# Two-layer modulated transformer backbone with gated FFNs, convolution and attention

A Trainium2 kernel in Tile, and a series of changes to it. Each change is traced through the code, then its result is given.

Each of the two layers runs a gated feed-forward block, a mixing block and a second feed-forward block over up to 768 token columns held in eight `xt` tiles. In `ffn`, `Combos` builds block operands from the token halves, each hidden unit `Up` takes seven block products on TensorE into PSUM banks (a head does the first two for four units), and ScalarE and VectorE scale, gate and split the results for the `down` products. Weights come in by `nc.sync` DMA into small rings (`raw`, `rawd`), are split into high and low parts in the rings `w` and `wd`, and are refilled as products consume them. The generator `ada` computes modulation columns a few steps at a time, paced by `tick` inside the feed-forward loop. Dependencies between tiles order the engines, while slot counts per tag and the order of the code decide when a tile can be written.

## The inputs

The reference program's inputs, by name, type and shape:

~~~text
x: float32 [1, 512, 1024]
c: float32 [1, 1024]
ctx: float32 [1, 256, 1024]
c_ctx: float32 [1024]
w_ada: float32 [2, 1024, 9216]
b_ada: float32 [2, 9216]
g_norm: float32 [2, 3, 1024]
w_ffn_in: float32 [2, 2, 1024, 5632]
w_ffn_out: float32 [2, 2, 2816, 1024]
w_in: float32 [2, 1024, 2080]
w_out: float32 [2, 1024, 1024]
w_dw: float32 [2, 31, 256]
b_dw: float32 [2, 256]
conv_norm_g: float32 [2, 256]
conv_norm_b: float32 [2, 256]
w_gla_gate: float32 [2, 2, 16, 128]
b_gla_gate: float32 [2, 2, 128]
gla_norm_g: float32 [2, 4, 64]
q_norm_g: float32 [2, 64]
k_norm_g: float32 [2, 64]
~~~

## The kernel

This version passes the check below. Parts that the changes do not touch are left out, as marked.

~~~python
import collections
import itertools
from contextlib import ExitStack
import concourse.bass as bass
import concourse.tile as tile
from concourse import mybir
from concourse._compat import with_exitstack
F32 = mybir.dt.float32
F32R = mybir.dt.float32r
I32 = mybir.dt.int32
AF = mybir.ActivationFunctionType
ALU = mybir.AluOpType
AX = mybir.AxisListType
PSUM = bass.MemoryType.PSUM
P = 128
D = 1024
KT = D // P
NX = 512
NCT = 256
T = NX + NCT
DEPTH = 2
FT = 22
N_MOD = 9
CONV_K = 31
EPS = 1e-6
TOKW = 416
O_BADA = 0
O_GN = 72
O_WDW = O_GN + 24
O_BDW = O_WDW + 62
O_CNG = O_BDW + 2
O_CNB = O_CNG + 2
O_GLG = O_CNB + 2
O_QN = O_GLG + 2
O_KN = O_QN + 1
CSTS = O_KN + 1
O_WG = CSTS
CSTW = O_WG + 256
G_ID = 0
G_CEN = 128
G_HM = 256
G_SEL = 260
G_UM = 262
G_ONE = 390
G_SEV = 391
GLBS = 394
G_UF = 394
G_UB = G_UF + 128
G_SF = G_UF + 256
G_SB = G_UF + 384
G_COS = G_UF + 512
G_SIN = G_COS + 512
GLBW = G_SIN + 512
SEGX = (0, NX)
SEGC = (NX, NCT)
SLOTS = {"a": 4, "b": 4, "c": 2, "d": 6, "A": 8, "E": 5, "F": 4, "v": 1, "q": 2, "m": 4}
HOLD = 2
ORDER = ['k001k1coos2oo2r', 'k101ock0o2323soro']
PD = [0, 1, 0, 1, 2, 2, 2, 2]
GN = [13, 16, 18, 19, 22, 24]
PC = [0, 1, 0, 1, 1, 1, 1, 0]
TAPS = 16
TP = 0
CP = 6
NS = [1, 4, 5]
APS = 0
FS = [2, 2]
FP = 1
FN = 2
FSTEP = 1
AM = 0
LA = 2
HEADS = 4
RAW = 4
RING = 5
DRAW = 2
DRING = 3
@with_exitstack
def backbone_kernel(ctx: ExitStack, tc: tile.TileContext, xT_d, cT_d, wada_d, w1_d, w2_d, wt_d, wk_d, wo_d,
                    cst_d, glb_d, out_d):
    nc = tc.nc
    const = ctx.enter_context(tc.tile_pool(name="const", bufs=1))
    wp = ctx.enter_context(tc.tile_pool(name="wp", bufs=1))
    sp = ctx.enter_context(tc.tile_pool(name="sp", bufs=1))
    sm = ctx.enter_context(tc.tile_pool(name="sm", bufs=4))
    big = ctx.enter_context(tc.tile_pool(name="big", bufs=2, space=PSUM))
    sml = ctx.enter_context(tc.tile_pool(name="sml", bufs=2, space=PSUM))
    park = ctx.enter_context(tc.tile_pool(name="park", bufs=1, space=bass.MemoryType.DRAM))
    glb = const.tile([P, GLBS], F32, name="glb")
    cst = [const.tile([P, CSTS], F32, name=f"cst{l}") for l in range(DEPTH)]
    mods = [const.tile([P, 2, N_MOD * KT], F32, name=f"mods{l}") for l in range(DEPTH)]
    gs = [const.tile([P, 2, 3 * KT], F32, name=f"gs{l}") for l in range(DEPTH)]
    spad = const.tile([P, 2 * KT + 30], F32, name="spad")
# ... lines 94 to 101 left out
    def slot(tag, name, shape=(P, T), dt=F32):
        return sp.tile(list(shape), dt, tag=tag, name=name, bufs=SLOTS[tag[0]])
    def htiles(g, name, n=T):
        hh = [slot(("aaaacddd"[k]) + g, f"{name}h{k}", (P, n), F32R) for k in range(KT)]
        hl = [slot(("bbbbcddd"[k]) + g, f"{name}l{k}", (P, n), F32R) for k in range(KT)]
        return hh, hl
    def bigt(name):
        return big.tile([P, 1024], F32, tag="big", name=name)
    def smlt(name, shape=(P, 512), tag="sml"):
        return sml.tile(list(shape), F32, tag=tag, name=name, bufs=2 if tag == "sml" else 1)
    def load(src, n=1024):
        r = wp.tile([P, 1024], F32, tag="raw", name="raw", bufs=RAW)
        nc.sync.dma_start(out=r[:, :n], in_=src)
        return r
    def load_half(src):
        r = wp.tile([P, 512], F32, tag="rawd", name="rawd", bufs=DRAW)
        nc.sync.dma_start(out=r[:, :src.shape[1]], in_=src)
        return r
    def unit(src, tag="w"):
        n = src.shape[1]
        w = wp.tile([P, 2, 512], F32R, tag=tag, name=tag, bufs=RING if tag == "w" else DRING)
        split(w[:, 0, :n], w[:, 1, :n], src)
        return w[:, 0], w[:, 1]
    def load_split(src, n=512):
        r = load(src, 2 * n)
        u = [unit(r[:, i * n:(i + 1) * n], ("w", "wd")[i]) for i in range(2)]
        return lambda k: tuple(v[:, k % 4 * P:(k % 4 + 1) * P] for v in u[k // 4])
    def split(hi, lo, src):
        nc.scalar.copy(out=hi, in_=src)
        nc.vector.tensor_tensor(out=lo, in0=src, in1=hi.bitcast(F32), op=ALU.subtract)
    def rsqrt(v, n):
        y = sm.tile([P, 12], F32, tag="rsq_y", name="rsq_y")[:, :n]
        nv = sm.tile([P, 12], F32, tag="rsq_n", name="rsq_n")[:, :n]
        a = sm.tile([P, 12], F32, tag="rsq_a", name="rsq_a")[:, :n]
        nc.vector.tensor_scalar(out=y.bitcast(I32), in0=v.bitcast(I32), scalar1=1, scalar2=None,
                                op0=ALU.logical_shift_right)
        nc.vector.tensor_scalar(out=nv, in0=v, scalar1=-0.5, scalar2=None, op0=ALU.mult)
        nc.vector.tensor_scalar(out=y.bitcast(I32), in0=y.bitcast(I32), scalar1=-1.0,
                                scalar2=float(0x5F3759DF), op0=ALU.mult, op1=ALU.add)
        for _ in range(3):
            nc.vector.tensor_tensor(out=a, in0=y, in1=y, op=ALU.mult)
            nc.vector.tensor_tensor(out=a, in0=a, in1=nv, op=ALU.mult)
            nc.vector.scalar_tensor_tensor(out=y, in0=a, scalar=1.5, in1=y, op0=ALU.add, op1=ALU.mult)
        return y
    def ada_out(l, m, ks, nv, src):
        n = len(ks)
        c = m * KT + ks[0]
        for v in range(nv):
# ... lines 150 to 155 left out
            elif m in (2, 8):
                nc.vector.tensor_scalar(out=d, in0=d, scalar1=0.5, scalar2=None, op0=ALU.mult)
    def ada(l, todo):
        work = [(m, half, b) for m in todo for half in range(2) for b in range(2)]
        def fetch(m, half, b):
            rs = [slot("m", "adaw", (P, 512)) for _ in range(4)]
            for k, r in enumerate(rs):
                nc.sync.dma_start(out=r, in_=wada_d[l, m, 4 * b + k, :, half * 512:(half + 1) * 512])
            return rs
        nxt = fetch(*work[0])
        yield
        for i, (m, half, b) in enumerate(work):
            nv = 1 if l == DEPTH - 1 and m >= 5 else 2
            if b == 0:
                ps = smlt("adaps", tag="ao")
            for k, r in enumerate(nxt):
                nc.tensor.matmul(out=ps[32 * k:32 * k + 32, :], lhsT=spad[:, 2 * (4 * b + k):][:, :32], rhs=r, start=b == 0,
                                 stop=b == 1, skip_group_check=True, tile_position=(0, 32 * k))
            if i + 1 < len(work) and b == 0:
                nxt = fetch(*work[i + 1])
            if b == 1:
                a = slot("q", "adasb", (P, 512))
                nc.scalar.copy(out=a, in_=ps)
                if i + 1 < len(work):
                    nxt = fetch(*work[i + 1])
                yield
                ps = smlt("adapt", tag="ao")
                for s in range(4):
                    nc.tensor.matmul(out=ps[:, 2 * s:2 * s + 2], lhsT=a[:, s * P:(s + 1) * P], rhs=sev,
                                     start=True, stop=True, skip_group_check=True)
                ada_out(l, m, range(4 * half, 4 * half + 4), nv, lambda v: ps[:, v:8:2])
            yield
    def ada_first(l):
        cT = slot("c2", "cT", (P, KT, 2))
        nc.sync.dma_start(out=cT, in_=cT_d)
        nc.sync.dma_start(out=cst[l], in_=cst_d[l][:, :CSTS])
        nc.sync.dma_start(out=glb[:, :P], in_=glb_d[:, :P])
        nc.sync.dma_start(out=glb[:, G_ONE:], in_=glb_d[:, G_ONE:GLBS])
        nc.scalar.activation(out=sc, in_=cT, func=AF.Silu)
        nc.vector.memset(spad[:, 2 * KT:], 0.0)
        tags = iter(["a2"] * 4 + ["b2"] * 4 + ["d2"] * 6 + ["a1"] * 4 + ["b1"] * 4 + ["d1"] * 6 + ["E"] * 4)
        for half in range(2):
            for m in (1, 0):
                tag = "pj" if m > half else "ao"
                ps = smlt("adaps", tag=tag)
                for b in range(2):
                    rs = [slot(next(tags), "adaw", (P, 512)) for _ in range(4)]
                    for k, r in enumerate(rs):
                        nc.sync.dma_start(out=r, in_=wada_d[l, m, 4 * b + k, :, half * 512:(half + 1) * 512])
                    for k, r in enumerate(rs):
                        nc.tensor.matmul(out=ps[32 * k:32 * k + 32, :], lhsT=spad[:, 2 * (4 * b + k):][:, :32], rhs=r,
                                         start=b == 0, stop=b == 1, skip_group_check=True, tile_position=(0, 32 * k))
                a = slot("q", "adasb", (P, 512))
                nc.scalar.copy(out=a, in_=ps)
                ps = smlt("adapt", tag=tag)
                for s in range(4):
                    nc.tensor.matmul(out=ps[:, 2 * s:2 * s + 2], lhsT=a[:, s * P:(s + 1) * P], rhs=sev,
                                     start=True, stop=True, skip_group_check=True)
                ada_out(l, m, range(4 * half, 4 * half + 4), 2, lambda v: ps[:, v:8:2])
            yield
    def chain(*gens):
        for g in gens:
            yield from g
    def advance(gen, n=1):
        for _ in range(n):
            if next(gen, StopIteration) is StopIteration:
                return
    xt = [None] * KT
    class Stats:
        def __init__(self):
            self.acc = {}
            self.last = {}
            self.n = collections.Counter()
        def square(self, seg, k):
            t0, n = seg
            self.n[t0] += 1
            if self.n[t0] == 1:
                self.acc[t0] = slot("m", "acc", (P, 512))
                nc.scalar.activation(out=self.acc[t0][:, :n], in_=xt[k][:, t0:t0 + n], func=AF.Square)
                return False
            s = slot("m", "sq", (P, 512))
            nc.scalar.activation(out=s[:, :n], in_=xt[k][:, t0:t0 + n], func=AF.Square)
            if self.n[t0] < KT:
                nc.gpsimd.tensor_tensor(out=self.acc[t0][:, :n], in0=self.acc[t0][:, :n], in1=s[:, :n], op=ALU.add)
                return False
            self.last[t0] = s
            return True
        def spread(self, seg, st=None):
            t0, n = seg
            nt = n // P
            srcs = [self.acc[t0][:, :n], self.last[t0][:, :n]]
            if st is None:
                st = bigt("st")
                self.rb = rb = st[:, 512:1024]
            else:
                self.rb, st = st[:, :n], st[:, n:]
                rb = self.rb
            for i, src in enumerate(srcs):
                for t in range(nt):
                    nc.tensor.matmul(out=st[:, t:t + 1], lhsT=src[:, t * P:(t + 1) * P], rhs=ones,
                                     start=(i == 0 and t == 0), stop=(i == len(srcs) - 1 and t == nt - 1), skip_group_check=True)
            var = sm.tile([P, 4], F32, tag="var", name="var")
            nc.vector.tensor_scalar(out=var[:, :nt], in0=st[:, :nt], scalar1=1.0 / D, scalar2=EPS,
                                    op0=ALU.mult, op1=ALU.add)
            r = rsqrt(var[:, :nt], nt)
            yield
            for t in range(nt):
                nc.tensor.transpose(out=rb[:, t * P:(t + 1) * P], in_=r[:, t:t + 1].to_broadcast([P, P]),
                                    identity=ident)
            yield
    class Norm(Stats):
        def __init__(self, l, j, g):
            super().__init__()
            self.l, self.j, self.g = l, j, g
            self.hh = None
            self.pending = iter(())
        def feed(self, seg, k, j):
            done = self.square(seg, k)
            if seg == SEGX:
                advance(self.pending, PD[j])
            if done:
                advance(self.pending, KT)
                self.pending = self.finish(seg)
                if seg == SEGX:
                    advance(self.pending, KT + 2)
        def finish(self, seg):
# ... lines 282 to 288 left out
            for k in range(KT):
                a = slot("F", "nrm")
                hi, lo = self.hh[k][:, t0:t0 + n], self.hl[k][:, t0:t0 + n]
                shift = mods[l][:, v, 3 * j * KT + k:3 * j * KT + k + 1]
                nc.vector.scalar_tensor_tensor(out=a[:, :n], in0=xt[k][:, t0:t0 + n],
                                               scalar=gs[l][:, v, j * KT + k:j * KT + k + 1], in1=rb[:, :n],
                                               op0=ALU.mult, op1=ALU.mult)
                nc.scalar.activation(out=hi, in_=a[:, :n], func=AF.Identity, bias=shift)
                nc.vector.scalar_tensor_tensor(out=lo, in0=a[:, :n], scalar=shift, in1=hi.bitcast(F32), op0=ALU.add,
                                               op1=ALU.subtract)
                yield
    class Combos(Stats):
        TAGS = {"b": ["a2"] * 4 + ["b2"] * 4, "13": ["d2"] * 4 + ["c1"] * 2 + ["d1"] * 2, "24": ["a1"] * 4 + ["b1"] * 4,
                "22": ["d1"] * 4}
        def __init__(self, l, j, nh, room, apart=False):
            super().__init__()
            self.apart = apart
            self.l, self.j, self.nh, self.w = l, j, nh, nh + 2
            self.r = slot("v", "rinv", (P, 2, self.w))
            nc.gpsimd.memset(self.r[:, :, nh:], 1.0)
            self.factor = [self.factors(0)]
            self.x = {n: [None] * 4 for n in ("11", "21", "22", "T1", "T2", "T3", "T4")}
            self.b, self.room = {}, ("F", room)
            self.have = collections.Counter()
            self.steps = 0
            self.todo = []
        def half(self, h):
            return (h * self.nh, self.nh)
        def parts(self, h):
            a, b = h * self.nh, (h + 1) * self.nh
            return [(t, n, v) for t, n, v in ((a, min(b, NX) - a, 0), (max(a, NX), b - max(a, NX), 1)) if n > 0]
        def feed(self, h, k, j):
            if self.square(self.half(h), k) and h == 0:
                self.later(2, lambda: advance(self.factor[0]))
                self.later(5, lambda: advance(self.factor[0], 2))
            l, nh = self.l, self.nh
            i, p = divmod(k, 4)
            if (h, p) not in self.b:
                self.b[h, p] = slot(self.room[h], f"h{h}", (P, 2, self.w))
            a = self.b[h, p]
            for t, n, v in self.parts(h):
                o = t - h * nh
                nc.scalar.activation(out=a[:, i, o:o + n], in_=xt[k][:, t:t + n], func=AF.Copy,
                                     scale=gs[l][:, v, self.j * KT + k:self.j * KT + k + 1])
            c = 3 * self.j * KT + k
            nc.scalar.copy(out=a[:, i, nh:], in_=mods[l][:, v, c:c + 1].to_broadcast([P, 2]))
            self.have[h, p] += 1
            if self.apart and h == 0:
                if i == 0:
                    self.x["11"][p], self.x["21"][p] = zip(*[[v[:, e] for e in range(2)] for v in (
                        slot(t, "xb" + c, (P, 2, self.w), F32R) for t, c in zip(self.TAGS["b"][2 * p:], "hl"))])
                split(*self.x[("11", "21")[i]][p], a[:, i])
            elif self.have[h, p] == 2:
                self.combine(h, p)
            self.step()
        def later(self, n, act):
            self.todo.append((self.steps + n, act))
        def step(self):
            self.steps += 1
            due = [t for t in self.todo if t[0] < self.steps]
            self.todo = [t for t in self.todo if t[0] >= self.steps]
            for _, act in sorted(due, key=lambda t: t[0]):
                act()
        def factors(self, h, st=None):
            yield from self.spread(self.half(h), st)
            nc.scalar.copy(out=self.r[:, h, :self.nh], in_=self.rb[:, :self.nh])
            yield
        def pair(self, lag, name, src, tags, names, p):
            shape = (P, len(names), self.w)
            made = []
            def high():
                made.extend(slot(t, name + "hl"[i], shape, F32R) for i, t in enumerate(tags))
                nc.scalar.copy(out=made[0], in_=src)
                for e, n in enumerate(names):
                    self.x[n][p] = made[0][:, e], made[1][:, e]
            def low():
                nc.vector.tensor_tensor(out=made[1], in0=src, in1=made[0].bitcast(F32), op=ALU.subtract)
            self.later(lag, high)
            self.later(lag + 1, low)
        def combine(self, h, p):
            a = self.b[h, p]
# ... lines 370 to 385 left out
        def single(self, lag, a, p):
            made = []
            def high():
                made.append(slot(self.TAGS["22"][p], "x22", (P, 2, self.w), F32R))
                nc.scalar.copy(out=made[0][:, 0], in_=a[:, 1])
                self.x["22"][p] = made[0][:, 0], made[0][:, 1]
            def low():
                nc.vector.tensor_tensor(out=made[0][:, 1], in0=a[:, 1], in1=made[0][:, 0].bitcast(F32),
                                        op=ALU.subtract)
            self.later(lag, high)
            self.later(lag + 1, low)
    def mm3(outs, w, m, segs, first, last):
        for o, (t0, n) in zip(outs, segs):
            nc.tensor.matmul(out=o, lhsT=w[0], rhs=m[0][:, t0:t0 + n], start=first, stop=False)
# ... lines 400 to 411 left out
    def plan():
# ... lines 413 to 415 left out
        late = []
        def add(f, r):
            seq.append(("p", f, r))
            seq.extend(late)
            late.clear()
# ... lines 421 to 438 left out
    PLAN = plan()
    class Feed:
        def __init__(self, l, i):
            self.units = collections.deque()
            self.free = 0
            self.early = True
            self.src = self.ups(l, i)
            self.dunits = collections.deque()
            self.dsrc = self.downs(l, i)
            self.dearly = True
        def fill(self, n):
            if self.early:
                self.early = False
                next(self.src)
            for _ in range(n):
                u = next(self.src, None)
                if u is None:
                    self.free += 1
                else:
                    self.units.append(u)
        def dfill(self, n):
            if self.dearly:
                self.dearly = False
                next(self.dsrc)
            for _ in range(n):
                u = next(self.dsrc, None)
                if u is not None:
                    self.dunits.append(u)
        def get(self, n):
            return [self.units.popleft() for _ in range(n)]
        def dget(self, n):
            return [self.dunits.popleft() for _ in range(n)]
        def downs(self, l, i):
            lo, hi = slice(0, 512), slice(512, 1024)
            groups = [(fs, c) for n in range(FT // 2 - 2) for fs in [(2 * n, 2 * n + 1)] for c in (lo, hi)]
            groups = [(f, c) for fs, c in groups for f in fs] + [(f, lo) for f in range(FT - 4, FT - 1)]
            load = lambda n: load_half(w2_d[l, i, groups[n][0], :, groups[n][1]])
            r = [load(n) for n in range(DRAW)]
            yield
            for n in range(len(groups)):
                u = unit(r.pop(0), "wd")
                for m in ([], [2, 3])[n] if n < 2 else [n + DRAW]:
                    if m < len(groups):
                        r.append(load(m))
                yield u
        def ups(self, l, i):
            lo, hi = slice(0, 512), slice(512, 1024)
            pool = lambda out, a, b, op=ALU.subtract: nc.gpsimd.tensor_tensor(out=out, in0=a, in1=b, op=op)
            raws, s1 = {}, {}
            loads = [("h", f) for f in range(HEADS)] + [("u", f) for f in range(FT)]
            made = itertools.count()
            def stage(n):
                while len(raws) <= n and len(raws) < len(loads):
                    kind, f = loads[len(raws)]
                    raws[kind, f] = [load(w1_d[l, i, f])] + ([load(w1_d[l, i, FT + f])] if kind == "u" else [])
            def sums(f):
                if f >= FT or f in s1:
                    return
                ra, ru = raws["u", f]
                s1[f] = slot("q", "s1", (P, 512))
                pool(s1[f], ru[:, lo], ru[:, hi], ALU.add)
                pool(ru[:, lo], ra[:, lo], ru[:, lo])
                if f < HEADS:
# ... lines 502 to 516 left out
            for item in PLAN:
# ... lines 518 to 529 left out
                elif item[0] == "p":
# ... lines 531 to 535 left out
                    if r == 4 and f % 2 == 1 and f + 2 == FT - 1:
                        stage(HEADS + f + 1)
                        sums(f + 1)
                    elif r == 4 and f > 1 and f + 1 < FT:
                        sums(f + 1)
            rs = []
            for n, (f, c) in enumerate([(FT - 1, lo)] + [(f, hi) for f in range(FT - 4, FT)]):
                rs.append(load(w2_d[l, i, f, :, c], 512))
                if n:
                    yield unit(rs.pop(0)[:, :512])
            yield unit(rs.pop(0)[:, :512])
    ends_of = {}
    def ffn(l, i, cb, segs, fill, after, feed, nxt, between=None):
        j = 2 * i
        nh, wd = cb.nh, cb.w
        x = cb.x
        rf = [cb.r[:, h] for h in range(2)]
        n1 = [(a - nh, n, v) for a, n, v in cb.parts(1)]
        ends = ends_of[l, i]
        held = [0]
        def release(n):
            feed.fill(held[0])
            held[0] = n
        def prod(o, b, start, post=None):
            (hi, lo), = feed.get(1)
            for p in range(4):
                ws = slice(p * P, (p + 1) * P)
                for e, (w, m) in enumerate(((hi, b[p][0]), (hi, b[p][1]), (lo, b[p][0]))):
                    nc.tensor.matmul(out=o, lhsT=w[:, ws], rhs=m, start=start and p == 0 and e == 0,
                                     stop=p == 3 and e == 2, skip_group_check=True)
            if post is not None:
                post()
            release(1)
        add = lambda out, a, b: nc.vector.tensor_tensor(out=out, in0=a, in1=b, op=ALU.add)
        mul = lambda out, a, b: nc.vector.tensor_tensor(out=out, in0=a, in1=b, op=ALU.mult)
        silu = lambda a, bias: nc.scalar.activation(out=a, in_=a, func=AF.Silu, bias=bias)
        gate = lambda u, bias, v: nc.vector.scalar_tensor_tensor(out=u, in0=u, scalar=bias, in1=v, op0=ALU.add,
                                                                 op1=ALU.mult)
        steps = 2 + 6 * fill[1]
        early = 7 if (l, i) == (0, 0) else 0
        ticks = [0, 0]
        def tick():
            ticks[0] += 1
            n, first = ticks[0], 2 * HEADS + 8
            if n <= first:
                n = max(early * n // first, ticks[1])
            else:
                n = min(steps, early + (steps - early) * (n - first) // 190)
            advance(fill[0], n - ticks[1])
            ticks[1] = n
        class Up:
            def __init__(self, f, e, banks):
                self.f, self.banks = f, banks
                self.y = slot("F", "upy", (P, 2, wd))
                self.z = slot("F", "upz", (P, 2, wd))
                self.own = e is None
                self.v0 = self.y[:, 0] if e is None else e[:, 1]
                if e is not None:
                    nc.scalar.copy(out=banks[0], in_=e[:, 0])
            def product(self, r):
                a, b, c, d = self.banks
                y, z, v0 = self.y, self.z, self.v0
                o, name = ((a, "11"), (b, "21"), (d, "T1"), (a, "T2"), (a, "T3"), (c, "22"), (a, "T4"))[r]
                prod(o, x[name], r in (0, 2))
                if r == 0:
                    nc.scalar.copy(out=b, in_=a)
                elif r == 1:
                    mul(v0, b, rf[0])
                elif r == 2:
                    nc.scalar.copy(out=z[:, 1], in_=d)
                    if b is not None and self.own:
                        silu(v0[:, :nh], v0[:, nh:nh + 1])
                elif r == 3:
                    add(c, a, z[:, 1])
                elif r == 4:
                    add(z[:, 1], a, z[:, 1])
                    mul(z[:, 1], z[:, 1], rf[1])
                elif r == 5:
                    mul(y[:, 1], c, rf[1])
                else:
                    for t, n, v in n1:
                        silu(y[:, 1, t:t + n], (y[:, 1] if v else v0)[:, nh:nh + 1])
                    mul(z[:, 0], a, rf[0])
                    gate(z[:, 0, :nh], z[:, 0, nh:nh + 1], v0[:, :nh])
                    for t, n, v in n1:
                        gate(z[:, 1, t:t + n], z[:, v, nh:nh + 1], y[:, 1, t:t + n])
            def pair(self):
                t = ("E", "c2", "E", "d2")[self.f % 4]
                gh = slot(t, "gh", (P, 2, nh), F32R)
                gl = slot(t, "gl", (P, 2, nh), F32R)
                split(gh, gl, self.z[:, :, :nh])
                return tuple(v.rearrange("p a n -> p (a n)") for v in (gh, gl))
        def down_part(o, w, g, d, seg, qs):
            ds = slice(d % 4 * P, (d % 4 + 1) * P)
            for q in qs:
                mm3([o[:, :seg[1]]], (w[q][0][:, ds], w[q][1][:, ds]), g[q], [seg], q == 0, q == len(w) - 1)
        def down_seg(w, g, d, seg, tag):
            o = smlt("dn", tag=tag)
            down_part(o, w, g, d, seg, range(len(w)))
            add_gated(l, 3 * j + 2, d, seg, o)
        flip = itertools.cycle(["sml", "pj", "sml"])
        w = [None]
        def down(g, d):
# ... lines 639 to 642 left out
            if d % 4 == 3:
                feed.dfill(2)
        def tail(g):
            release(0)
            w = [feed.dget(3) + feed.get(1), feed.get(4)]
            for e, seg in enumerate(ends):
                for n, d in enumerate(range(KT) if e == 0 else (4, 5, 0, 6, 1, 7, 2, 3)):
                    if e == 0 and d == 0:
                        o = [smlt("dn", tag=t) for t in ("sml", "pj")]
                        for v in range(2):
                            down_part(o[v], w[0], g, v, seg, (0, 1))
                    if e == 0 and d < 2:
                        down_part(o[d], w[0], g, d, seg, (2, 3))
                        add_gated(l, 3 * j + 2, d, seg, o[d])
                    else:
                        down_seg(w[d // 4], g, d, seg, ("sml", "pj", "sml", "ao")[d % 4])
                    if nxt is not None and e == 1 and n == 2:
                        nxt.dfill(0)
                        nxt.fill(0)
                    if nxt is not None and e == 1 and n in (5, 6):
                        nxt.fill(2 if n == 5 else RING - 2)
                    after(seg, d, n)
        with tc.manual_schedule():
            head = {}
            t0 = bigt("up")
            for f in range(HEADS):
                o = t0[:, :wd] if f == 3 else smlt("up", tag=("sml", "sml", "pj")[f])[:, :wd]
                e = slot(("c2", "c2", "d2", "d2")[f], "head", (P, 2, wd))
                head[f] = e, o
                prod(o, x["11"], True)
                nc.scalar.copy(out=e[:, 0], in_=o)
                if between is not None:
                    continue
                if f == 2:
                    advance(cb.factor[0], 3)
                elif f == 3:
                    t1 = bigt("up")
                    cb.factor.append(cb.factors(1, t1[:, :512]))
                    advance(cb.factor[1])
                cb.step()
                tick()
            if between is not None:
                between()
                advance(fill[0])
                ticks[1] = 1
                advance(cb.factor[0], 3)
                t1 = bigt("up")
                cb.factor.append(cb.factors(1, t1[:, :512]))
                advance(cb.factor[1])
            for f in range(HEADS):
                e, o = head[f]
                prod(o, x["21"], False, lambda: nc.scalar.copy(out=e[:, 1], in_=o))
                cb.step()
                tick()
            while cb.todo:
                cb.step()
            main = [t[:, c:c + wd] for t in (t0, t1) for c in (0, 512)]
            def mark(banks):
                for o in banks:
                    nc.tensor.matmul(out=o, lhsT=x["11"][0][0][:, :P], rhs=x["11"][0][0], start=True, stop=True,
                                     skip_group_check=True)
            mark([main[n] for n in (0, 1, 3)])
            g, ups = {}, {}
            turn = itertools.cycle([(0, 2, 3, 1), (2, 0, 1, 3)])
            value = [head[f][0][:, 1] for f in range(HEADS)]
            def begin(f):
                if f in (1, FT - 1):
                    banks = [smlt("upb", tag=t)[:, :wd] for t in ("sml", "sml", "pj", "ao")[:3 + (f > 1)]]
                    mark(banks)
                    banks[1:1] = [None] * (f == 1)
                else:
                    banks = [main[n] for n in next(turn)]
                if f == FT - 2:
                    advance(fill[0], 1000)
                ups[f] = Up(f, head.pop(f)[0] if f in head else None, banks)
            for item in PLAN[2 * HEADS:]:
                kind, f, *r = item
                if kind == "p":
                    if r[0] == 6 and f in (1, 2):
                        begin(f + 1)
                    if f not in ups:
                        begin(f)
                    ups[f].product(r[0])
                    if 2 * r[0] - 4 + f < HEADS and f < 2:
                        e = value[2 * r[0] - 4 + f]
                        mul(e, e, rf[0])
                        silu(e[:, :nh], e[:, nh:nh + 1])
                    if item == ("p", 1, 2):
                        advance(cb.factor[1], 2)
                        mark(main[2:3])
                    if item in (("p", 0, 3), ("p", 0, 4), ("p", 1, 6)):
                        feed.dfill(DRING // 3)
                    if f < FT - 2:
                        tick()
                elif kind == "g":
                    g[f] = ups.pop(f).pair()
                else:
                    down((g[2 * f], g[2 * f + 1]), r[0])
                    tick()
            tail([g[f] for f in range(FT - 4, FT)])
    PJ = ("pj", "ao")
    SWAP = [(i + 16) % 32 for i in range(32)]
    def col(l, o):
        return cst[l][:, o:o + 1]
    def mix(l, nm, last, gr, new_norm, ends, feed):
        hh, hl = nm.hh, nm.hl
        o_ = "2"
        gB, gC, gG, gD = "d" + o_, "a" + o_, "b" + o_, "c" + o_
        own = [SEGX] if last else [SEGX, SEGC]
        both = [SEGX, SEGC]
        no = sum(n for _, n in own)
        nto = no // P
# ... lines 755 to 764 left out
        def pair(a, b, *more):
            todo = (a, b) + more
            gens = [proj(m, [SEGC, SEGX] if segs == both else segs, ev, 1) for m, segs, ev in todo]
            for g, (_, segs, _) in zip(gens, todo):
                if segs == both:
                    advance(g, KT)
            for _ in range(KT):
                advance(gens[0])
                advance(gens[1])
            for g in gens[2:]:
                advance(g, KT)
        flip = itertools.count()
        solo = []
        def pjt(name):
            return smlt(name, tag=PJ[1 if solo else next(flip) % 2])
        def run(gen):
            for _ in gen:
                pass
        def stats(src, nt, st):
            st = st[:, :16].rearrange("p (t h) -> p t h", h=2)
            for t in range(nt):
                nc.tensor.matmul(out=st[:, t, :], lhsT=src[:, t * P:(t + 1) * P], rhs=sel2, start=True, stop=True)
            return st
        def inv_rms(st, nt):
            var = sm.tile([P, 12], F32, tag="var12", name="var12")
            nc.vector.tensor_scalar(out=var[:, :2 * nt], in0=st[:, :nt, :].rearrange("p t h -> p (t h)"),
                                    scalar1=1.0 / 64, scalar2=EPS, op0=ALU.mult, op1=ALU.add)
            return rsqrt(var[:, :2 * nt], 2 * nt)
        def spread(r, nt):
            rb = bigt("spread")
            w = slot("F", "rexp", (P, 12, 64))
            nc.scalar.copy(out=w[:, :2 * nt, :], in_=r.unsqueeze(2).to_broadcast([P, 2 * nt, 64]))
            wv = w.rearrange("p a b -> p (a b)")
            for t in range(nt):
                nc.tensor.transpose(out=rb[:, t * P:(t + 1) * P], in_=wv[:, t * P:(t + 1) * P], identity=ident)
            return rb
        pk = park.tile([P, KT, T], F32, name=f"park{l}", tag=f"park{l}")
        for k in range(KT):
            nc.sync.dma_start(out=pk[:, k, :no], in_=xt[k][:, :no])
        csn = wp.tile([P, 1024], F32, tag="raw", name="csn", bufs=RAW)
# ... lines 805 to 821 left out
            def ev_gate(p, s, sg=sg):
                nc.scalar.activation(out=sg[:, s], in_=p, func=AF.Sigmoid)
            def ev_val(p, s, sg=sg, c=c):
                dst = hx[c][:, 15:15 + NX] if s.start == 0 else hc[:, c, 15:15 + NCT]
                nc.vector.tensor_tensor(out=dst, in0=sg[:, s], in1=p, op=ALU.mult)
# ... lines 827 to 834 left out
        def ev_k(p, s):
            nc.scalar.activation(out=kx[:, s], in_=p, func=AF.Copy, scale=col(l, O_KN))
            nc.scalar.activation(out=tmp[:, s], in_=p, func=AF.Square)
# ... lines 838 to 856 left out
        for t in range(6):
# ... lines 858 to 860 left out
            gk = sm.tile([P, 32], F32, tag="gk", name="gk")
# ... lines 862 to 865 left out
        def vtok(t):
            return vt[t // 3][:, t % 3, :]
# ... lines 868 to 883 left out
        def lat(t, d):
            return la[t // 3][:, t % 3, d * P:(d + 1) * P]
# ... lines 886 to 900 left out
        for d in range(2):
# ... lines 902 to 906 left out
            dc = sm.tile([P, 12], F32, tag=f"dec{d}", name=f"dec{d}", bufs=1)
# ... lines 908 to 995 left out
        def gate(a):
            def ev_r(p, s):
                sr = slot("F", "sr", (P, 512))
                n = s.stop - s.start
                nc.scalar.activation(out=sr[:, :n], in_=p, func=AF.Silu)
                nc.vector.tensor_tensor(out=oT[a][:, s], in0=oT[a][:, s], in1=sr[:, :n], op=ALU.mult)
            run(proj(6 + a, own, ev_r))
        def rope(x, sh):
            nc.vector.stream_shuffle(out=sh[:, :NX], in_=x[:, :NX], mask=SWAP)
            nc.gpsimd.tensor_tensor(out=sh[:, :NX], in0=sh[:, :NX], in1=sin, op=ALU.mult)
            nc.gpsimd.tensor_tensor(out=x[:, :NX], in0=x[:, :NX], in1=cos, op=ALU.mult)
            nc.vector.tensor_tensor(out=x[:, :NX], in0=x[:, :NX], in1=sh[:, :NX], op=ALU.add)
        def copy_rows(dst, d0, src, s0, n):
            nc.sync.dma_start(out=dst[d0:d0 + 64, :n].bitcast(F32), in_=src[s0:s0 + 64, :n].bitcast(F32))
        K2, Q2, NRQ = [], {}, {}
# ... lines 1011 to 1031 left out
        def queries(m, step=KT):
# ... lines 1033 to 1035 left out
            def ev_q(p, s):
                nc.scalar.activation(out=x[:, s], in_=p, func=AF.Copy, scale=col(l, O_QN))
                nc.scalar.activation(out=tmp[:, s], in_=p, func=AF.Square)
# ... lines 1039 to 1045 left out
            NRQ[m] = sm.tile([P, 12], F32, tag=f"rq{m}", name=f"rq{m}", bufs=1)
# ... lines 1047 to 1070 left out
        def mixed():
            for t, s in zip((mh, ml), htiles(gr, "m")):
                t.extend(s)
            for a in range(2):
                split(mh[2 + a][:, :no], ml[2 + a][:, :no], oT[a][:, :no])
# ... lines 1076 to 1115 left out
        def keys(t):
            ks = both if t < 4 else [SEGC]
            return ks, ks[0][0], sum(n for _, n in ks)
        def scores(m, t, e):
            ks, k0, nk = keys(t)
            if (t, e) == (0, 0):
                sums[m] = sm.tile([P, 12], F32, tag="sums", name="sums", bufs=2)
# ... lines 1123 to 1131 left out
            mn = sm.tile([P, 1], F32, tag="mn", name="mn")
# ... lines 1133 to 1230 left out
        def out_seg(w, d, h):
# ... lines 1232 to 1235 left out
            add_gated(l, 5, d, seg, o)
            nx.feed(h, d, 0)
        hold = HOLD
        order = [0, 4, 1, 5, 2, 6, 3, 7]
# ... lines 1240 to 1243 left out
        ws = [load_split(wo_d[l, d]) for d in order[-hold:]]
        feed.fill(RING - hold)
        for h in range(2):
            for i in range(hold):
                out_seg(ws[i], order[i - hold], h)
        feed.fill(RING - len(feed.units))
        return nx
    nc.vector.memset(mods[DEPTH - 1][:, 1, 5 * KT:], 0.0)
    first = ada_first(0)
    advance(first)
    cb = Combos(0, 0, T // 2, "b1", True)
    both = [SEGX, SEGC]
    halves = [(0, T // 2), (T // 2, T // 2)]
    for l in range(DEPTH):
        ends_of[l, 0] = [SEGC, SEGX]
        ends_of[l, 1] = [SEGX] if l == DEPTH - 1 else halves
    feeds = {(l, i): Feed(l, i) for l in range(DEPTH) for i in range(2)}
    def load_x(ks):
        for k in ks:
            xt[k] = slot("A", f"xt{k}")
            nc.sync.dma_start(out=xt[k], in_=xT_d[:, k, :])
    load_x(range(4))
    feeds[0, 0].fill(0)
    for k in range(4):
        cb.feed(0, k, 0)
    feeds[0, 0].fill(RING)
    def between():
        load_x(range(4, KT))
        advance(first, 2)
        for k in range(4, KT):
            cb.feed(0, k, 0)
        for k in range(KT):
            cb.feed(1, k, 0)
        nc.sync.dma_start(out=glb[:, P:G_ONE], in_=glb_d[:, P:G_ONE])
        nc.sync.dma_start(out=cst[1], in_=cst_d[1][:, :CSTS])
    none = (iter(()), 0)
    for l in range(DEPTH):
        last = l == DEPTH - 1
        nxt = Norm(l, 1, "1")
        todo = range(2, N_MOD) if l == 0 else range(5, N_MOD)
        ffn(l, 0, cb, both, (ada(l, todo), len(todo)), nxt.feed, feeds[l, 0], None, between if l == 0 else None)
        cb = mix(l, nxt, last, "1", lambda: Combos(l, 2, NX // 2 if last else T // 2, "E"),
                 [(0, NX // 2), (NX // 2, NX // 2)] if last else halves, feeds[l, 1])
        if not last:
            lazy = []
            def after(seg, d, j):
                if not lazy:
                    lazy.append(Combos(l + 1, 0, T // 2, "b1"))
                lazy[0].feed(int(seg[0] > 0), d, j)
            ffn(l, 1, cb, both, (ada(1, range(5)), 5), after, feeds[l, 1], feeds[l + 1, 0])
            cb = lazy[0]
        else:
            def store(seg, d, j):
                t0, n = seg
                nc.sync.dma_start(out=out_d[:, d, t0:t0 + n], in_=xt[d][:, t0:t0 + n])
            ffn(l, 1, cb, [SEGX], none, store, feeds[l, 1], None)
def _layout(inputs):
    import numpy as np
# ... lines 1302 to 1326 left out
    for l in range(DEPTH):
# ... lines 1328 to 1333 left out
        c[:, O_QN] = np.tile(g["q_norm_g"][l], 2)
        c[:, O_KN] = np.tile(g["k_norm_g"][l], 2)
# ... lines 1336 to 1367 left out
def kernel(**inputs):
# ... lines 1369 to 1373 left out
    for name, a in _layout(inputs).items():
        arrays[f"in_{name}_dram"] = a
        args.append(nc.dram_tensor(f"in_{name}_dram", a.shape, mybir.dt.from_np(a.dtype), kind="ExternalInput").ap())
    args.append(nc.dram_tensor("out_0_dram", (P, KT, NX), F32, kind="ExternalOutput").ap())
# ... lines 1378 to 1383 left out
~~~

## The check

Each version is built for the chip and then run in the instruction-level simulator with its race detector on. The run must end, and the outputs must be finite and agree with the reference within bounds. A version can fail by a data race (a PSUM bank conflict among them), a semaphore race, a deadlock, NaN or inf, wrong values, a read of memory that it has not written, or a refusal by the build. The simulator fills memory that was never written with NaN and refuses most reads of bytes that still belong to an earlier tile. Tile gives a tile its slot at its first write; tiles of one tag take their slots in the order in which the code first writes them, while other ready work may be reordered; a deadlock over slots is found when the kernel is built.

## Change 1, to the kernel above

~~~diff
--- before.py
+++ after.py
@@ -240,16 +240,12 @@
                 return False
             self.last[t0] = s
             return True
-        def spread(self, seg, st=None):
+        def spread(self, seg):
             t0, n = seg
             nt = n // P
             srcs = [self.acc[t0][:, :n], self.last[t0][:, :n]]
-            if st is None:
-                st = bigt("st")
-                self.rb = rb = st[:, 512:1024]
-            else:
-                self.rb, st = st[:, :n], st[:, n:]
-                rb = self.rb
+            st = bigt("st")
+            self.rb = rb = st[:, 512:1024]
             for i, src in enumerate(srcs):
                 for t in range(nt):
                     nc.tensor.matmul(out=st[:, t:t + 1], lhsT=src[:, t * P:(t + 1) * P], rhs=ones,
@@ -306,7 +302,7 @@
             self.l, self.j, self.nh, self.w = l, j, nh, nh + 2
             self.r = slot("v", "rinv", (P, 2, self.w))
             nc.gpsimd.memset(self.r[:, :, nh:], 1.0)
-            self.factor = [self.factors(0)]
+            self.factor = self.factors()
             self.x = {n: [None] * 4 for n in ("11", "21", "22", "T1", "T2", "T3", "T4")}
             self.b, self.room = {}, ("F", room)
             self.have = collections.Counter()
@@ -318,9 +314,7 @@
             a, b = h * self.nh, (h + 1) * self.nh
             return [(t, n, v) for t, n, v in ((a, min(b, NX) - a, 0), (max(a, NX), b - max(a, NX), 1)) if n > 0]
         def feed(self, h, k, j):
-            if self.square(self.half(h), k) and h == 0:
-                self.later(2, lambda: advance(self.factor[0]))
-                self.later(5, lambda: advance(self.factor[0], 2))
+            self.square(self.half(h), k)
             l, nh = self.l, self.nh
             i, p = divmod(k, 4)
             if (h, p) not in self.b:
@@ -349,9 +343,26 @@
             self.todo = [t for t in self.todo if t[0] >= self.steps]
             for _, act in sorted(due, key=lambda t: t[0]):
                 act()
-        def factors(self, h, st=None):
-            yield from self.spread(self.half(h), st)
-            nc.scalar.copy(out=self.r[:, h, :self.nh], in_=self.rb[:, :self.nh])
+        def factors(self):
+            nh, nt = self.nh, self.nh // P
+            st = smlt("st", tag="ao")
+            s = st[:, 512 - 2 * nt:]
+            srcs = [(i, h, v[h * nh]) for i, v in enumerate((self.acc, self.last)) for h in range(2)]
+            for i, h, src in srcs:
+                for t in range(nt):
+                    c = h * nt + t
+                    nc.tensor.matmul(out=s[:, c:c + 1], lhsT=src[:, t * P:(t + 1) * P], rhs=ones, start=i == 0 and c == 0,
+                                     stop=i == 1 and c == 2 * nt - 1, skip_group_check=True)
+            var = sm.tile([P, 12], F32, tag="var12", name="var12")[:, :2 * nt]
+            nc.vector.tensor_scalar(out=var, in0=s, scalar1=1.0 / D, scalar2=EPS, op0=ALU.mult, op1=ALU.add)
+            r = rsqrt(var, 2 * nt)
+            for h in range(2):
+                yield
+                for t in range(nt):
+                    c = h * nt + t
+                    nc.tensor.transpose(out=st[:, t * P:(t + 1) * P], in_=r[:, c:c + 1].to_broadcast([P, P]),
+                                        identity=ident)
+                nc.scalar.copy(out=self.r[:, h, :nh], in_=st[:, :nh])
             yield
         def pair(self, lag, name, src, tags, names, p):
             shape = (P, len(names), self.w)
@@ -576,9 +587,9 @@
         ticks = [0, 0]
         def tick():
             ticks[0] += 1
-            n, first = ticks[0], 2 * HEADS + 8
+            n, first = ticks[0], HEADS + 10
             if n <= first:
-                n = max(early * n // first, ticks[1])
+                n = max(early * (n - first + 10) // 10, ticks[1])
             else:
                 n = min(steps, early + (steps - early) * (n - first) // 190)
             advance(fill[0], n - ticks[1])
@@ -664,7 +675,7 @@
                     after(seg, d, n)
         with tc.manual_schedule():
             head = {}
-            t0 = bigt("up")
+            t0, t1 = bigt("up"), bigt("up")
             for f in range(HEADS):
                 o = t0[:, :wd] if f == 3 else smlt("up", tag=("sml", "sml", "pj")[f])[:, :wd]
                 e = slot(("c2", "c2", "d2", "d2")[f], "head", (P, 2, wd))
@@ -673,25 +684,20 @@
                 nc.scalar.copy(out=e[:, 0], in_=o)
                 if between is not None:
                     continue
-                if f == 2:
-                    advance(cb.factor[0], 3)
-                elif f == 3:
-                    t1 = bigt("up")
-                    cb.factor.append(cb.factors(1, t1[:, :512]))
-                    advance(cb.factor[1])
+                if f == 3:
+                    advance(cb.factor)
                 cb.step()
                 tick()
             if between is not None:
                 between()
+                advance(cb.factor)
                 advance(fill[0])
                 ticks[1] = 1
-                advance(cb.factor[0], 3)
-                t1 = bigt("up")
-                cb.factor.append(cb.factors(1, t1[:, :512]))
-                advance(cb.factor[1])
             for f in range(HEADS):
                 e, o = head[f]
                 prod(o, x["21"], False, lambda: nc.scalar.copy(out=e[:, 1], in_=o))
+                if f > 1:
+                    advance(cb.factor)
                 cb.step()
                 tick()
             while cb.todo:
@@ -701,7 +707,8 @@
                 for o in banks:
                     nc.tensor.matmul(out=o, lhsT=x["11"][0][0][:, :P], rhs=x["11"][0][0], start=True, stop=True,
                                      skip_group_check=True)
-            mark([main[n] for n in (0, 1, 3)])
+            mark(main)
+            advance(cb.factor)
             g, ups = {}, {}
             turn = itertools.cycle([(0, 2, 3, 1), (2, 0, 1, 3)])
             value = [head[f][0][:, 1] for f in range(HEADS)]
@@ -727,9 +734,6 @@
                         e = value[2 * r[0] - 4 + f]
                         mul(e, e, rf[0])
                         silu(e[:, :nh], e[:, nh:nh + 1])
-                    if item == ("p", 1, 2):
-                        advance(cb.factor[1], 2)
-                        mark(main[2:3])
                     if item in (("p", 0, 3), ("p", 0, 4), ("p", 1, 6)):
                         feed.dfill(DRING // 3)
                     if f < FT - 2:
~~~

The change computes both halves' factors in one generator using a single "ao" bank, allocates `t1` beside `t0`, marks all of `main` at once, and retimes `tick`'s early steps to end at `HEADS + 10`. Two things are to be checked: whether `st` is copied into `cb.r` before ada next writes an "ao" tile, and whether the m = 2 columns of `mods[0]` are written before the first `add_gated` reads them.

The generator writes `st` at its first advance, copies half 0 at the second and half 1 at the third. In layer 0's first `ffn` the first advance follows `between()`, and the next two come at `f == 2` and `f == 3` of the second pass, ahead of ticks 3 and 4. The `advance(fill[0])` in between only runs `fetch`, which writes no "ao" tile. `tick` asks for `7 * (t - 4) // 10` steps, but never fewer than 1, so step 2, the first to write `adaps`, comes at tick 7. In every other `ffn` `early` is 0, so ada takes no step through tick 14, while the copies are issued before tick 8. Thus `st` is read out first.

For m = 2, step 4 of `ada` calls `ada_out` for columns 0 to 3 and step 7 for columns 4 to 7. Tick 14 asks for 7 steps. A `down` needs `pair` of two units, and `z` is finished only at `r == 6`: the head gives 4 ticks, and two units give 5 further products each, so 14 ticks precede any `add_gated`. All eight columns are written by then.

Verdict: it passes the check.

Result: the version passed the check.

## Change 2, to the kernel above

~~~diff
--- before.py
+++ after.py
@@ -457,9 +457,6 @@
                 else:
                     self.units.append(u)
         def dfill(self, n):
-            if self.dearly:
-                self.dearly = False
-                next(self.dsrc)
             for _ in range(n):
                 u = next(self.dsrc, None)
                 if u is not None:
@@ -474,12 +471,10 @@
             groups = [(f, c) for fs, c in groups for f in fs] + [(f, lo) for f in range(FT - 4, FT - 1)]
             load = lambda n: load_half(w2_d[l, i, groups[n][0], :, groups[n][1]])
             r = [load(n) for n in range(DRAW)]
-            yield
             for n in range(len(groups)):
                 u = unit(r.pop(0), "wd")
-                for m in ([], [2, 3])[n] if n < 2 else [n + DRAW]:
-                    if m < len(groups):
-                        r.append(load(m))
+                if n + DRAW < len(groups):
+                    r.append(load(n + DRAW))
                 yield u
         def ups(self, l, i):
             lo, hi = slice(0, 512), slice(512, 1024)
~~~

The change removes the early start of `downs`, so `dfill(0)` loads nothing and the first real `dfill` issues the loads, and it reloads one `rawd` half after each unit while halves remain. Two things are to be checked: whether the loads now queued on `nc.sync` get their two `rawd` slots without waiting on work stuck behind them, and whether `r` still hands each unit the half that `groups` names.

With the bare `yield` gone, the first `next(self.dsrc)` happens in the `dfill` at `("p", 0, 3)`: it queues loads 0 and 1, makes unit 0, queues load 2 and yields. `rawd` has two slots. The feed before has made units of all its 39 halves once its `tail` takes the last three with `feed.dget(3)`, and `tri` and `wg`, which `mix` loads through `load_half`, are read within `mix`, so both slots are free for loads 0 and 1. Load `n + 2` reuses the slot of half `n`, whose only reader, the `split` in `unit`, stands just before it. That `split` needs its own half, loaded earlier, and a `wd` slot: the first three units fill the three slots of `DRING`, and their earlier holders were read by matmuls already issued; every unit is made in the same `dfill` call as before. Each load thus waits on work ahead of it.

`r` starts as halves 0 and 1. Step `n` pops half `n` and appends half `n + 2`, so the list holds `n + 1` and `n + 2` in order. The guard `n + DRAW < len(groups)` stops after half 38, and steps 37 and 38 only pop. Each unit gets the half of `groups[n]`, and every counted `dfill` step yields one unit.

Verdict: it passes the check.

Result: the version passed the check.

## Change 3, to the kernel above

~~~diff
--- before.py
+++ after.py
@@ -703,30 +703,22 @@
                                      skip_group_check=True)
             mark([main[n] for n in (0, 1, 3)])
             g, ups = {}, {}
-            turn = itertools.cycle([(0, 2, 3, 1), (2, 0, 1, 3)])
-            value = [head[f][0][:, 1] for f in range(HEADS)]
-            def begin(f):
-                if f in (1, FT - 1):
-                    banks = [smlt("upb", tag=t)[:, :wd] for t in ("sml", "sml", "pj", "ao")[:3 + (f > 1)]]
-                    mark(banks)
-                    banks[1:1] = [None] * (f == 1)
-                else:
-                    banks = [main[n] for n in next(turn)]
-                if f == FT - 2:
-                    advance(fill[0], 1000)
-                ups[f] = Up(f, head.pop(f)[0] if f in head else None, banks)
+            turn = 0
             for item in PLAN[2 * HEADS:]:
                 kind, f, *r = item
                 if kind == "p":
-                    if r[0] == 6 and f in (1, 2):
-                        begin(f + 1)
                     if f not in ups:
-                        begin(f)
+                        if f in (1, FT - 1):
+                            banks = [smlt("upb", tag=t)[:, :wd] for t in ("sml", "sml", "pj", "ao")[:3 + (f > 1)]]
+                            mark(banks)
+                            banks[1:1] = [None] * (f == 1)
+                        else:
+                            banks = [main[n] for n in ((0, 2, 3, 1), (2, 0, 1, 3))[turn % 2]]
+                            turn += 1
+                        if f == FT - 2:
+                            advance(fill[0], 1000)
+                        ups[f] = Up(f, head.pop(f)[0] if f in head else None, banks)
                     ups[f].product(r[0])
-                    if 2 * r[0] - 4 + f < HEADS and f < 2:
-                        e = value[2 * r[0] - 4 + f]
-                        mul(e, e, rf[0])
-                        silu(e[:, :nh], e[:, nh:nh + 1])
                     if item == ("p", 1, 2):
                         advance(cb.factor[1], 2)
                         mark(main[2:3])
~~~

The change inlines `begin` at each unit's first planned product, drops the early `begin(f + 1)` calls, and removes the `value` list with its `mul` and `silu`. Two things are to be checked: whether each head's `e[:, 1]` is still scaled by `rf[0]` and passed through `silu` before `gate` reads it as `v0`, and whether each `Up` takes its banks only after the previous user's last read.

For `f` below `HEADS` the second head pass leaves a plain copy of the bank, after the "21" product is added to it, in `e[:, 1]`, and `Up` takes it as `self.v0` with `self.own` False. The `mul(v0, b, rf[0])` at `r == 1` is not reached for these units, because the head has already done products 0 and 1, and the `silu` at `r == 2` asks for `self.own`. The deleted lines on `value` were the only ones to scale and activate these four tiles. At `r == 6`, `gate(z[:, 0, :nh], z[:, 0, nh:nh + 1], v0[:, :nh])` therefore multiplies by an unnormalised, linear value.

The banks are not at fault. `turn` counts the same units as the cycle did, so units 2 and 3 get the same banks; their `nc.scalar.copy(out=banks[0], in_=e[:, 0])` is only issued later, and tracked dependencies hold it behind earlier reads of that bank.

So token half 0 of 4 of the 22 hidden blocks is wrong in all four calls of `ffn`. `pair` splits that `z`, the down products add it into `xt`, and `store` writes `xt` out: finite, but wrong, output.

Verdict: it gives wrong values.

Result: the version gave wrong values.

~~~text
output 0 (1, 512, 1024): relative error 1.383e+01 (under 2e-2 is asked for); farthest at (0, 192, 606): -3438.76806640625 for -31.220272064208984
~~~
